# A change to a kernel

A Trainium2 kernel in raw Bass. Each change is traced through the code before it is run; then its result is given, and at the end why.

## The inputs

From the reference program:

~~~python
D_MODEL = 1024
BATCH = 1
SEQ = 1024
DEPTH = 1
DEC_BATCH = 8
DEC_SEQ = 4
PAST_LEN = 1024
PAGE_SIZE = 128
MLA_HEADS = 8
MLA_NOPE = 64
MLA_ROPE = 32
MLA_V = 64
MLA_Q_LORA = 256
MLA_KV_LORA = 128
MLA_SCALE = (MLA_NOPE + MLA_ROPE) ** -0.5
Q_BLOCK = 128
RET_HEADS = 4
RET_DK = 128
RET_DV = 128
RET_CHUNK = 128
N_EXPERTS = 64
N_GROUPS = 8
TOPK_GROUPS = 4
TOP_K = 6
EXPERT_FF = 256
SHARED_FF = 256
ROUTED_SCALE = 2.5
MOE_BLOCK = 128
ROPE_BASE = 10000.0
LN_EPS = 1e-5
RMS_EPS = 1e-6
DEEPNORM_ALPHA = (2 * DEPTH) ** 0.25
DEEPNORM_BETA = (8 * DEPTH) ** -0.25
IN_SPLITS = (MLA_Q_LORA, MLA_KV_LORA, MLA_ROPE, RET_HEADS * RET_DK, RET_HEADS * RET_DK,
             RET_HEADS * RET_DV, RET_HEADS * RET_DV, D_MODEL, D_MODEL)
IN_WIDTH = sum(IN_SPLITS)
kernel_name = 'hybrid_mla_retention_moe_deepnorm_step'
~~~

The reference program's inputs, by name, type and shape:

~~~text
x_prompt: float32 [1, 1024, 1024]
x_sample: float32 [8, 4, 1024]
cache_ckv: float32 [80, 128, 128]
cache_krope: float32 [80, 128, 32]
state_ret: float32 [8, 4, 128, 128]
page_table: int32 [8, 8]
w_in: float32 [1024, 4512]
q_norm_g: float32 [256]
w_q_up: float32 [256, 768]
kv_norm_g: float32 [128]
w_uk: float32 [128, 512]
w_uv: float32 [128, 512]
ret_gn_g: float32 [512]
w_mla_o: float32 [512, 1024]
w_ret_o: float32 [512, 1024]
w_out: float32 [1024, 1024]
ln1_g: float32 [1024]
ln1_b: float32 [1024]
w_router: float32 [1024, 64]
router_bias: float32 [64]
w_exp_gate: float32 [64, 1024, 256]
w_exp_up: float32 [64, 1024, 256]
w_exp_down: float32 [64, 256, 1024]
w_sh_gate: float32 [1024, 256]
w_sh_up: float32 [1024, 256]
w_sh_down: float32 [256, 1024]
ln2_g: float32 [1024]
ln2_b: float32 [1024]
~~~

## The kernel

This version passes the check below. Parts that the changes do not touch are left out, as marked.

~~~python
from contextlib import ExitStack
import concourse.bass as bass
from concourse import mybir
ALU = mybir.AluOpType
ACT = mybir.ActivationFunctionType
F32 = mybir.dt.float32
F32R = mybir.dt.float32r
I32 = mybir.dt.int32
BF16 = mybir.dt.bfloat16
U32 = mybir.dt.uint32
AX = mybir.AxisListType
P = 128
D = 1024
KD = D // P
NT = 9
TOK = NT * P
# ... lines 17 to 20 left out
XT = 1056
# ... lines 22 to 24 left out
S = 1024
# ... lines 26 to 28 left out
NE, TOPK, FF = 64, 6, 256
# ... lines 30 to 36 left out
SCALE = (NOPE + ROPE) ** -0.5
QCH = ((0, 512), (512, 512), (1024, 128))
LAST_ORDER = range(NT)
NS = DB * DQ
# ... lines 41 to 45 left out
def project(nc, passed, banks, x_hi, x_lo, gw_sb, gw_in, gates, rot, rot_in, a_rot, ident, id_in, a_ident, xT, w_in, w_gate, proj):
    with ExitStack() as ctx:
        sb = lambda n, s, d=F32: ctx.enter_context(nc.sbuf_tensor(n, s, d))
        sem = lambda n: ctx.enter_context(nc.semaphore(n))
# ... lines 50 to 69 left out
        x_in = [sem(f"x_in{i}") for i in range(4)]
# ... lines 71 to 84 left out
        def _(sp):
# ... lines 86 to 97 left out
            with sp.Fori(0, NCHUNK // 2 - 1) as r:
                for c in range(2):
                    split, by_dve, by_act = sp.snap(r * 4 + (2 * c + 2)), sp.snap(r * 8 + (4 + 4 * c)), sp.snap(r * 8 + (4 + 4 * c))
# ... lines 101 to 270 left out
def attention(nc, passed, banks, cq_at, mixT, oT, pages, early, ident, ckv, krp, nxt, a, proj, retT, gateT):
    with ExitStack() as ctx:
        sb = lambda n, s, d=F32: ctx.enter_context(nc.sbuf_tensor("t_" + n, s, d))
        sem = lambda n: nc.alloc_semaphore("t_" + n)
# ... lines 275 to 337 left out
        after = lambda m: first[m] + n_groups(m)
# ... lines 339 to 345 left out
        def blocks(m, g):
# ... lines 347 to 443 left out
        def _(dve):
# ... lines 445 to 484 left out
            def softmax_max(m):
# ... lines 486 to 501 left out
                own = s[:, :, i * P:(i + 1) * P]
# ... lines 503 to 619 left out
        def _(pe):
# ... lines 621 to 714 left out
            def values(m):
# ... lines 716 to 723 left out
                last = 4 * c + 3
# ... lines 725 to 776 left out
def retention(nc, passed, banks, x_hi, x_lo, gw_sb, gw_in, first, rot, rot_in, ident, id_in, ckv, krp, a, proj, retT, gateT, out_ret_p, out_ret_s, out_ckv_p, out_ckv_s, out_kr_p, out_kr_s):
    with ExitStack() as ctx:
        sb = lambda n, s, d=F32: ctx.enter_context(nc.sbuf_tensor("r_" + n, s, d))
        sem = lambda n: nc.alloc_semaphore("r_" + n)
# ... lines 781 to 818 left out
        on = sb("on", [P, NT, P])
# ... lines 820 to 839 left out
        def _(sp):
# ... lines 841 to 850 left out
            def raw(i, h):
                x, ready = ((raw_q, rq_in), (raw_k, rk_in), (raw_v, rv_in))[i]
# ... lines 853 to 946 left out
        def _(dve):
            v = nc.vector
            cos, sin = rot[:, 0], rot[:, 1]
            def split(n):
                if n < NCH:
                    dve.wait_ge(gw_rounded, n + 1)
                    v.tensor_tensor(gw_lo[:, n % 2], gw_sb[:, n % 2], gw_hi[:, n % 2].bitcast(F32), ALU.subtract).then_inc(gw_split, 1)
# ... lines 954 to 1146 left out
        def _(pe):
# ... lines 1148 to 1174 left out
            for h in range(HR):
# ... lines 1176 to 1227 left out
                out_s = ps[4][0:NS, P:2 * P]
# ... lines 1229 to 1270 left out
def mixing(nc, passed, mixT, oT, pages, nxt, wo, wo1_in, a, gateT, tok_list):
    with ExitStack() as ctx:
        sb = lambda n, s, d=F32: ctx.enter_context(nc.sbuf_tensor("x_" + n, s, d))
        sem = lambda n: nc.alloc_semaphore("x_" + n)
# ... lines 1275 to 1323 left out
        def _(act):
            s_ = nc.scalar
            def weights(j, q):
                act.wait_ge(w_in_s[j % 2], 16 * (j // 2) + 16)
                act.wait_ge(b_done, 3 * max(j - 1, 0))
                s_.copy(w_hi[:, j % 2, 4 * q:4 * q + 4], w_raw[:, j % 2, 4 * q:4 * q + 4]).then_inc(w_hi_ok, 1)
            weights(0, 1)
            act.wait_ge(r_in, 64)
            for k in range(4):
                s_.copy(rT_hi[:, k], r_raw[:, k]).then_inc(r_hi_ok, 1)
            weights(1, 0)
            for k in range(4):
                s_.copy(oT_hi[:, k], oT[:, k]).then_inc(o_hi_ok, 1)
# ... lines 1337 to 1340 left out
            for k in range(KD):
                s_.copy(wo_hi[:, k], wo_raw[:, k]).then_inc(wo_hi_ok, 1)
# ... lines 1343 to 1446 left out
def trunk(nc, passed, begun, parts, mixT, ident, early, wo_parts, m_parts, wb, gu_in, ready, pages, wo1_in, w_d, d_in, acc_in, a, h_rows, tok_list, meta):
    with ExitStack() as ctx:
        sb = lambda n, s, d=F32: ctx.enter_context(nc.sbuf_tensor("m_" + n, s, d))
        sem = lambda n: nc.alloc_semaphore("m_" + n)
        G = 3
        xg, list_g, list_s, g_idx, x_in_e, lists_ok, g_ok, w_tok, slot_c, entry, listed = ready
# ... lines 1453 to 1503 left out
        T = ctx.enter_context(nc.psum_tensor("m_T", [P, 2, 512], F32))
        RK = ctx.enter_context(nc.psum_tensor("m_RK", [P, 2, 512], F32))
        R, K = RK[:, 0, :], RK[:, 1, :]
        (w_in_s, c_in, x_in, pl, wo1_hi_ok, wo1_lo_ok, m_hi_ok, m_lo_ok, y_done, z_ok, st, var_ok, rstd_ok,
         scaled, h_ok, h_out, turned, hT_ok, r_done, sc_ok, rt, rt_alone, rk_done, tot_done, slot_ok, gu_done, sgg_ok, a1_ok, act_ok,
         bk, meta_out, built, l_done, y_raw, up_done) = [sem(n) for n in (
# ... lines 1510 to 1512 left out
        x_in_s = [sem(f"x_in{s}") for s in range(3)]
        h_out_s = [sem(f"h_out{s}") for s in range(3)]
        strips_ok = sem("strips_ok")
        low_ok = sem("low_ok")
# ... lines 1517 to 1529 left out
        def _(sp):
# ... lines 1531 to 1547 left out
            for t in range(NT):
                sp.wait_ge(h_ok, t + 1)
                sp.dma_start(h_rows[tok(t), :], z[0:n_of(t), t % 3, :]).then_inc(h_out_s[t % 3], 16)
# ... lines 1551 to 1554 left out
            for t in range(2):
                sp.dma_start(early[:, t * D:(t + 1) * D], h_rows[tok(t), :]).then_inc(acc_in[t], 16)
            sp.wait_ge(bk, BK_STEPS)
            sp.dma_start(meta[0:P, :], meta_i[:]).then_inc(meta_out, 16)
            sp.dma_start(meta[P:P + 1, 0:1], nblk_i[0:1, :]).then_inc(meta_out, 16)
            sp.wait_ge(up_done, 3)
            sp.wait_ge(r_done, NT)
            for s in range(4):
                sp.dma_start(w_d[:, s].rearrange("p k n -> p (k n)"), a["w_exp_dn"][s]).then_inc(d_in[s], 16)
            sp.wait_ge(meta_out, 32)
        @block.gpsimd
        def _(pool):
# ... lines 1567 to 1577 left out
            def listing(t):
                for k in range(TOPK):
                    g.indirect_dma_start(tok_list, bass.IndirectOffsetOnAxis(ap=slot_c[:, t, k:k + 1], axis=0), entry[:, t, k, :], None).then_inc(listed, 16)
# ... lines 1581 to 1587 left out
            for s in range(4):
                pool.wait_ge(g_ok, s + 1)
                g.indirect_dma_start(xg[s][:], None, h_rows, bass.IndirectOffsetOnAxis(ap=g_idx[s][:, 0:1], axis=0), bounds_check=XT - 1, oob_is_err=False).then_inc(x_in_e[s], 16)
        @block.scalar
        def _(act):
            s_ = nc.scalar
            def rounded(t):
                n = n_of(t)
                act.wait_ge(y_done, max(t - 1, 0))
                s_.copy(m_hi[:, t % 2, :, 0:n], mixT[:, :, tok(t)]).then_inc(m_hi_ok, 1)
            def evac(t):
                n = n_of(t)
                act.wait_ge(m_lo_ok, min(t + 1, NT - 1))
                for q in range(2):
                    act.wait_ge(turned, 2 * t + q + 1)
                    s_.copy(hT[:, 4 * q:4 * q + 4, tok(t)], T[:, q, :].rearrange("p (k n) -> p k n", k=4)[:, :, 0:n]).then_inc(hT_ok, 1)
# ... lines 1604 to 1613 left out
            def kept(e):
                act.wait_ge(x_turned, 2 * e + 2)
                s_.copy(xT[:, e].rearrange("p k n -> p (k n)"), Y[1][:].rearrange("p q n -> p (q n)")).then_inc(xT_act, 1)
# ... lines 1617 to 1619 left out
            for n in range(KD):
                k = (n + 4) % KD
                s_.copy(wo1_hi[:, k], w_gu[:, k]).then_inc(wo1_hi_ok, 1)
# ... lines 1623 to 1630 left out
            for g in range(4):
                s_.copy(hb[0:NS, 0, 256 * g:256 * (g + 1)], Y[0][32 * g:32 * g + NS, 0, 0:256]).then_inc(strips_ok, 1)
            for s in range(4):
                act.dma_start(wb[s][:].rearrange("p q k n -> p (q k n)"), a["w_exp_gu"][s]).then_inc(gu_in[s], 16)
# ... lines 1635 to 1645 left out
            act.wait_ge(gu_in[2], 16)
            for j in range(4):
                s_.copy(half_hi[:, :, 2 * j:2 * j + 2, :], wb[2][:, :, 2 * j:2 * j + 2, :]).then_inc(w_hi_ok, 1)
# ... lines 1649 to 1651 left out
        def _(dve):
# ... lines 1653 to 1657 left out
            def statistics(t):
# ... lines 1659 to 1669 left out
                v.bn_stats(bst[0:n, t, 6:12], z[0:n, s, 512:D]).then_inc(st, 1)
# ... lines 1671 to 1736 left out
            def place(b):
# ... lines 1738 to 1753 left out
                if b == NT // G - 1:
                    last, ranks_last = slot[:, G - 1, :], r6[:, G - 1, :]
                    v.scalar_tensor_tensor(last.unsqueeze(1), last.unsqueeze(1), valid[:, NT - 1:NT], dump[:, NT - 1, :].unsqueeze(1), ALU.mult, ALU.add).then_inc(rt_alone, 1)
# ... lines 1757 to 1761 left out
            def build(b):
# ... lines 1763 to 1767 left out
                v.tensor_tensor(ranked[:], iota[:].unsqueeze(1).broadcast_to([P, G * TOPK, P]),
                                r6[:].rearrange("p t k -> p (t k)").unsqueeze(2).broadcast_to([P, G * TOPK, P]), ALU.is_equal).then_inc(built, 1)
                for d in range(2):
                    v.tensor_tensor(placed[:, :, d, :], oh[:], place_l[:, d, T0 * TOPK:(T0 + G) * TOPK].unsqueeze(2).broadcast_to([P, G * TOPK, NE]), ALU.mult).then_inc(built, 1)
# ... lines 1772 to 1859 left out
            for j in range(4):
                dve.wait_ge(w_hi_ok, j + 1)
                at_k = slice(2 * j, 2 * j + 2)
                v.tensor_tensor(w_lo[2][:, :, at_k, :], wb[2][:, :, at_k, :], half_hi[:, :, at_k, :].bitcast(F32), ALU.subtract).then_inc(w_lo_ok, 1)
        @block.tensor
        def _(pe):
# ... lines 1866 to 1975 left out
            for j in range(G * TOPK):
# ... lines 1977 to 1980 left out
            def turn_x(e):
                pe.wait_ge(x_in_e[e], 16)
                for q in range(2):
                    for k in range(4):
                        mm = t_.transpose(Y[1][:, q, k * P:(k + 1) * P], xg[e][:, (4 * q + k) * P:(4 * q + k + 1) * P], ident[:])
# ... lines 1986 to 1988 left out
            pe.wait_ge(gu_in[0], 16)
            pe.wait_ge(xT_act, 1)
            pe.wait_ge(a1_ok, 3)
            for k in range(KD):
                if k == 4:
# ... lines 1994 to 2000 stand in the diff
        W = 4
        xg, list_g, list_s, g_idx, x_in, lists_ok, g_ok, w_tok, slot_c, entry, listed = ready
        shared_aT, w_sd = shared
        w_gu = wb
        GX, xT, x_turned, xT_act, xT_dve, gu_done, w_hi_ok, w_lo_ok = begun
        xT_hi, xT_lo, half_hi, y_sb, w_lo = parts
# ... lines 2007 to 2009 left out
        act_s = sb("act_s", [P, 2, FF])
        aT = sb("aT", [P, 2, 2, P])
        w_hi_at = nc.sbuf_base
# ... lines 2013 to 2019 stand in the diff
        g2, b2 = ln2[:, 0, :], ln2[:, 1, :]
        S = [*GX, YS, AS]
        w_small = sb("w_small", [P, 2])
        diag_small = sb("diag_small", [P, 2, NS])
        w_part = sb("w_part", [P, NT, TOPK])
        sums = sb("sums", [P, NT, 2])
        shift = sb("shift", [P, NT])
        var = sb("var", [P, NT])
        rstd = sb("rstd", [P, NT])
        mhalf = sb("mhalf", [P, 1])
# ... lines 2030 to 2042 stand in the diff
            "over_in over_clear s_ok sig_ok a1_ok "
            "act_ok a_turned aT_ok d_done y_act y_dve".split()]
        block = ctx.enter_context(nc.Block())
        def wait_alone(eng, s, value):
            eng.wait_ge(s, value)
            eng.sem_inc(passed, 1)
        def quads(eng):
            return eng.value_load(meta[P:P + 1, 0:1], min_val=1, max_val=OVER // W)
        def number(eng, b, field, top):
            return eng.value_load(meta[bass.ds(b, 1), field:field + 1], min_val=0, max_val=top)
# ... lines 2053 to 2058 left out
        def _(sp):
            def gate_up(e, s):
                one = slice(e, e + 1) if isinstance(e, int) else bass.ds(e, 1)
                sp.dma_start(w_gu[s][:].rearrange("p q k n -> p (q k n)"), a["w_exp_gu"][one].rearrange("a p n -> p (a n)")).then_inc(gu_in[s], 16)
            def down(e, s):
                one = slice(e, e + 1) if isinstance(e, int) else bass.ds(e, 1)
                sp.dma_start(w_d[:, s].rearrange("p k n -> p (k n)"), a["w_exp_dn"][one].rearrange("a p n -> p (a n)")).then_inc(d_in[s], 16)
# ... lines 2066 to 2072 left out
            def overflow_list(b):
                first = number(sp, b, 1, LIST - P)
                sp.dma_start(over[:, bass.ds(b, 1), :].rearrange("p o two -> p (o two)"), tok_list[bass.ds(first, P), :]).then_inc(over_in, 16)
            for s in range(W):
                refill(1, s, W + s)
            sp.wait_ge(listed, 16 * TOPK * NT)
# ... lines 2079 to 2091 left out
                    refill(r, s, number(sp, sp.snap(r * W + (s - NE + W)), 0, NE - 1))
            r = sp.snap(more + (NE // W - 1))
            for s in range(W):
                refill(r, s, NE - W + s)
# ... lines 2096 to 2109 stand in the diff
            def weights_read(s):
# ... lines 2111 to 2166 stand in the diff
                    sp.dma_start(out_p[t * P:(t + 1) * P, :], acc[t][:]).then_inc(o_out, 16)
                else:
                    sp.dma_start(out_s, acc[t][0:NS]).then_inc(o_out, 16)
            sp.wait_ge(o_out, 16 * NT)
        @block.gpsimd
        def _(pool):
# ... lines 2173 to 2176 left out
            def gather(j, s, n_turned):
                wait_alone(pool, g_ok, j)
                wait_alone(pool, x_turned, n_turned)
                g.indirect_dma_start(xg[s][:], None, h_rows, bass.IndirectOffsetOnAxis(ap=g_idx[s][:, 0:1], axis=0), bounds_check=XT - 1, oob_is_err=False).then_inc(x_in[s], 16)
            def put_rows(n, c, s):
                pool.wait_ge(y_act, n)
                wait_alone(pool, y_dve, n)
                g.indirect_dma_start(y_rows, bass.IndirectOffsetOnAxis(ap=s_idx[s][:, 0:1], axis=0), y_sb[:, c, :], None, bounds_check=8 * XT - 1, oob_is_err=False).then_inc(y_out[c], 16)
            def listing(t):
                for k in range(TOPK):
                    g.indirect_dma_start(tok_list, bass.IndirectOffsetOnAxis(ap=slot_c[:, t, k:k + 1], axis=0), entry[:, t, k, :], None).then_inc(listed, 16)
# ... lines 2188 to 2190 left out
                    listing(NT - 2 + s)
                if s >= 2:
                    put_rows(s - 1, s % 2, s - 2)
            with pool.Fori(1, more + (NE // W - 1)) as r:
# ... lines 2195 to 2200 stand in the diff
            pool.wait_ge(pl, 1)
            for i, t in enumerate(LAST_ORDER):
                n = rows(t)
                pool.wait_ge(var_ok, i + 1)
                g.tensor_tensor(rstd[0:n, t:t + 1], var[0:n, t:t + 1], mhalf[0:n], ALU.pow).then_inc(rstd_ok, 1)
        @block.scalar
        def _(act):
# ... lines 2208 to 2211 left out
            def turned_act(n, c):
                act.wait_ge(a_turned, n)
                s_.copy(aT[:, c].rearrange("p k n -> p (k n)"), A[:, 0:2 * P]).then_inc(aT_ok, 1)
            def turned(n, c):
                act.wait_ge(x_turned, n)
                s_.copy(xT_hi[:, c].rearrange("p k n -> p (k n)"), GX[1][:].rearrange("p q n -> p (q n)")).then_inc(xT_act, 1)
            def rounded(s, n_in, c, part):
                act.wait_ge(gu_in[s], n_in)
                for j in (2 * part, 2 * part + 1):
                    s_.copy(w_hi[c][:, :, 2 * j:2 * j + 2, :], w_gu[s][:, :, 2 * j:2 * j + 2, :]).then_inc(w_hi_ok, 1)
            def kept(n, c, stored):
# ... lines 2223 to 2225 left out
                s_.copy(y_sb[:, c, 0:512], Y[0][:]).then_inc(y_act, 1)
            gate(1, 0)
            for s in range(1, W):
                turned(2 * s + 4, 1 - s % 2)
                for part in range(2):
                    if s >= 2:
                        if part == 0:
                            kept(s - 1, s % 2, None)
                        rounded((s + 1) % W, 16 if s < W - 1 else 32, 1 - s % 2, part)
                    if part == 0:
                        turned_act(s, 1 - s % 2)
                gate(s + 1, s % 2)
            more = quads(act)
            def four(r, last=False):
                for s in range(W):
                    c, n_in = s % 2, at(act, r, 16, 16 if s < W - 1 else 32)
                    if not (last and s == W - 1):
                        turned(at(act, r, 2 * W, 2 * s + 4), 1 - c)
                    kept(at(act, r, W, s - 1), c, at(act, r, 8 * W, 16 * (s // 2) - 16))
                    if not (last and s == W - 1):
                        rounded((s + 1) % W, n_in, 1 - c, 0)
                    turned_act(at(act, r, W, s), 1 - c)
                    if not (last and s == W - 1):
                        rounded((s + 1) % W, n_in, 1 - c, 1)
                    gate(at(act, r, W, s + 1), c)
            with act.Fori(1, more + (NE // W - 1)) as r:
                four(r)
            four(act.snap(more + (NE // W - 1)), last=True)
            r = act.snap(more + NE // W)
# ... lines 2255 to 2263 stand in the diff
                act.wait_ge(shift_ok, i + 1)
                act.wait_ge(sq_ok, i)
                s_.activation(junk[0:n, 2], acc[t][0:n], ACT.Square, bias=shift[0:n, t:t + 1], accum_out=sums[0:n, t, 1:2]).then_inc(sq_ok, 1)
            for i in range(NT):
                squares(i)
        @block.vector
        def _(dve):
            v = nc.vector
            n_added, tile_added = [0], {}
            def take(j, s, n_in):
                dve.wait_ge(x_in[s], n_in)
# ... lines 2275 to 2292 left out
            def kept(n, c):
                dve.wait_ge(d_done, n)
                dve.wait_ge(s_ok, n)
                v.tensor_copy(y_sb[:, c, 512:D], Y[1][:]).then_inc(y_dve, 1)
# ... lines 2297 to 2307 left out
            def four(r, last=False):
                for s in range(W):
                    c = s % 2
                    if not last:
                        take(at(dve, r, W, s + 4), s, at(dve, r, 16, 16))
                    if not (last and s == W - 1):
# ... lines 2314 to 2317 left out
                    if not (last and s == W - 1):
                        residue(at(dve, r, W, s), (s + 1) % W, 1 - c)
                    if last and s == W - 2:
                        small_weights()
                    if last and s == W - 1:
                        for t, k in ((0, 5), (1, 4), (1, 5)):
                            add_row(t, k)
                    gated(at(dve, r, W, s + 1), c)
# ... lines 2326 to 2344 stand in the diff
                    own = slice(NS * (k % 4), NS * (k % 4 + 1))
                    dve.wait_ge(small_w_ok, k + 1)
                    v.tensor_scalar(diag_small[own, k // 4, :], ident[own, own], w_small[own, k // 4:k // 4 + 1], None, ALU.mult).then_inc(small_ok, 1)
            with dve.Fori(1, NE // W - 2) as r:
# ... lines 2349 to 2359 left out
                four(r)
            v.tensor_scalar(w_part[:], w_tok[:], 1.0 / ALPHA, None, ALU.mult).then_inc(part_ok, 1)
            for k in range(TOPK):
                own = slice(NS * (k % 4), NS * (k % 4 + 1))
# ... lines 2364 to 2378 stand in the diff
                dve.wait_ge(pe_done, i + 1)
                if t in tile_added:
                    dve.wait_ge(added, tile_added[t])
                else:
                    dve.wait_ge(acc_in[t], 16)
                v.scalar_tensor_tensor(acc[t][0:n], acc[t][0:n], ALPHA, S[i % 4][0:n].rearrange("p c n -> p (c n)"), ALU.mult, ALU.add, accum_out=sums[0:n, t, 0:1]).then_inc(joined, 1)
            def mean(i):
# ... lines 2386 to 2388 left out
                v.tensor_scalar(shift[0:n, t:t + 1], sums[0:n, t, 0:1], -1.0 / D, None, ALU.mult).then_inc(shift_ok, 1)
            def variance(i):
# ... lines 2391 to 2393 left out
                v.tensor_scalar(var[0:n, t:t + 1], sums[0:n, t, 1:2], 1.0 / D, LN_EPS, ALU.mult, ALU.add).then_inc(var_ok, 1)
            def gain(i):
# ... lines 2396 to 2398 left out
                v.scalar_tensor_tensor(acc[t][0:n], acc[t][0:n], shift[0:n, t:t + 1], g2[0:n], ALU.add, ALU.mult).then_inc(gained, 1)
            def scaled(i):
                t = LAST_ORDER[i]
                n = rows(t)
# ... lines 2403 to 2416 stand in the diff
                mean(i)
                scaled(i - 1)
            join(NT - 1)
            mean(NT - 1)
# ... lines 2421 to 2425 left out
        def _(pe):
            t_ = nc.tensor
            def turn(s, n_in, n_free):
                pe.wait_ge(x_in[s], n_in)
                if n_free is not None:
                    pe.wait_ge(xT_dve, n_free)
                for q in range(2):
                    for k in range(4):
                        mm = t_.transpose(T[q][:, k * P:(k + 1) * P], xg[s][:, (4 * q + k) * P:(4 * q + k + 1) * P], ident[:])
                    mm.then_inc(x_turned, 1)
            def down(n, c, s, n_in, n_free):
                pe.wait_ge(d_in[s], n_in)
# ... lines 2438 to 2462 left out
            pe.wait_ge(gu_in[1], 16)
# ... lines 2464 to 2475 left out
            def four(r, last=False):
                for s in range(W):
# ... lines 2478 to 2480 left out
                    if not (last and s >= 2):
# ... lines 2482 to 2484 left out
            four(pe.snap(more + (NE // W - 1)), last=True)
# ... lines 2486 to 2488 left out
            def shared_down(i):
                t = LAST_ORDER[i]
                n = rows(t)
                if i >= 4:
                    pe.wait_ge(joined, i - 3)
                for c in range(2):
                    for k in range(2):
# ... lines 2496 to 2516 stand in the diff
            shared_down(3)
            pe.wait_ge(y_act, at(pe, r, W, 0))
            pe.wait_ge(y_dve, at(pe, r, W, 0))
# ... lines 2520 to 2529 left out
def program(nc, a, o):
# ... lines 2531 to 2534 left out
    gateT = dram("gateT", (2 * D, XT))
    h_rows = dram("h_rows", (XT, D))
    y_rows = dram("y_rows", (8 * TOK, D))
# ... lines 2538 to 2545 stand in the diff
        banks = front.enter_context(nc.psum_tensor("banks", [P, 8, 512], F32))
        ident = whole.enter_context(nc.sbuf_tensor("ident", [P, P], F32))
        early = whole.enter_context(nc.sbuf_tensor("early", [P, 2 * D], F32))
        ckv = early[:, 0:NT * KVL].rearrange("p (t c) -> p t c", t=NT)
        krp = early[:, NT * KVL:NT * (KVL + NOPE + ROPE)].rearrange("p (t c) -> p t c", t=NT)
        with (nc.sbuf_tensor("x_hi", [P, KD, XT], F32R) as x_hi, nc.sbuf_tensor("x_lo", [P, KD, XT], F32R) as x_lo,
              nc.sbuf_tensor("gw_sb", [P, 2, KD, P], F32) as gw_sb, nc.sbuf_tensor("gw_hi", [P, 2, KD, P], F32R) as gw_hi,
              nc.sbuf_tensor("gw_lo", [P, 2, KD, P], F32R) as gw_lo, nc.sbuf_tensor("rot", [P, 2, NT, 64], F32) as rot):
            gates = (gw_hi, gw_lo, [banks[:, 0, :], banks[:, 1, :]], gw_rounded, gw_split, g_mm)
            project(nc, passed, banks, x_hi, x_lo, gw_sb, gw_in, gates, rot, rot_in, a["rope64"], ident, id_in, a["ident"], a["xT"], a["w_in"], a["w_gate"], proj)
            with nc.cleanup_on_exit():
                cq_at = retention(nc, passed, banks, x_hi, x_lo, gw_sb, gw_in, gates, rot, rot_in, ident, id_in, ckv, krp, a, proj, retT, gateT, o["ret_p"], o["ret_s"],
                          o["ckv_p"], o["ckv_s"], o["kr_p"], o["kr_s"])
        mix_at = nc.sbuf_base
        with nc.sbuf_tensor("mixT", [P, KD, XT], F32) as mixT, ExitStack() as ctx:
            oT = mixT[:, 4:8, :]
            pages_at = nc.sbuf_base
            pages = ctx.enter_context(nc.sbuf_tensor("pages", [P, 9216], F32))
            w_d = mixT[:].rearrange("p k t -> p (k t)")[:, 0:8 * D].rearrange("p (s k n) -> p s k n", s=4, k=2)
# ... lines 2565 to 2569 left out
            wo, wb, m_parts, xg = [], [], [], []
            acc_at = nc.sbuf_base
            def halves(c):
                for part in ("hi", "lo"):
                    at = nc.sbuf_base
                    wo.append(ctx.enter_context(nc.sbuf_tensor(f"wo{c}_{part}", [P, KD, 512], F32R)))
# ... lines 2576 to 2580 left out
            for part in ("hi", "lo"):
                at = nc.sbuf_base
                m_parts.append(ctx.enter_context(nc.sbuf_tensor(f"m_{part}", [P, 2, KD, P], F32R)))
                for q in range(2):
                    xg.append(nc.alloc_sbuf_tensor_at(f"xg{len(xg)}", [P, D], F32, offset=at + 4 * D * q))
            lists_at = nc.sbuf_base - 4 * 4 * D
            parts_at = nc.sbuf_base
            m_parts.append(ctx.enter_context(nc.sbuf_tensor("z_rows", [P, 3, D], F32)))
            strips_at = nc.sbuf_base
            m_parts.append(ctx.enter_context(nc.sbuf_tensor("strips", [P, 3, D], F32)))
            m_parts.append(nc.alloc_sbuf_tensor_at("ranked", [P, 3 * TOPK, P], BF16, offset=strips_at))
            m_parts.append(nc.alloc_sbuf_tensor_at("placed", [P, 3 * TOPK, 2, NE], BF16, offset=lists_at))
            parts = (nc.alloc_sbuf_tensor_at("xT_hi", [P, 2, KD, P], F32R, offset=pages_at),
                     nc.alloc_sbuf_tensor_at("xT_lo", [P, 2, KD, P], F32R, offset=parts_at + 4 * 4 * D),
                     nc.alloc_sbuf_tensor_at("half_hi", [P, 2, KD, FF], F32R, offset=parts_at),
                     pages[:, 2 * D:4 * D].rearrange("p (c n) -> p c n", c=2),
                     [nc.alloc_sbuf_tensor_at(f"w_lo{q}", [P, 2, KD, FF], F32R, offset=acc_at + 16 * D * q) for q in range(4)])
            late = nc.alloc_sbuf_tensor_at("acc", [P, NT, D], F32, offset=mix_at)
# ... lines 2599 to 2607 stand in the diff
            list_g = ctx.enter_context(nc.sbuf_tensor("list_g", [P, NE + OVER + 4], U32))
            list_s = ctx.enter_context(nc.sbuf_tensor("list_s", [P, NE + OVER + 4], U32))
            g_idx = [ctx.enter_context(nc.sbuf_tensor(f"g_idx{s}", [P, 1], U32)) for s in range(4)]
            ready = (xg, list_g, list_s, g_idx, x_in, lists_ok, g_ok, w_tok, slot_c, entry, listed)
            shared = (pages[:, 6144:6144 + 2 * XT].rearrange("p (k n) -> p k n", k=2), pages[:, 4096:4096 + 2 * D].rearrange("p (k n) -> p k n", k=2))
            GX = [ctx.enter_context(nc.psum_tensor(n, [P, 2, 512], F32)) for n in ("e_G", "e_T")]
# ... lines 2614 to 2620 stand in the diff
    x = np.concatenate([i["x_prompt"].reshape(1024, D), i["x_sample"].reshape(32, D), np.zeros((96, D), f)])
    pos = np.concatenate([np.arange(S), np.tile(PAST + np.arange(DQ), DB), np.zeros(96)]).astype(f)
    def angles(half):
        inv = f(10000.0) ** (-np.arange(half, dtype=f) / f(half))
        ang = pos[:, None] * inv[None, :]
        return np.cos(ang).astype(f), np.sin(ang).astype(f)
    def rows(c, s):
        return np.stack([c, s]).reshape(2, NT, P, -1).transpose(2, 0, 1, 3).reshape(P, -1)
# ... lines 2629 to 2632 left out
    wq = np.concatenate([wq[:, :, 0:NOPE].reshape(QL, 4, P), np.stack([straight, swapped], axis=2).reshape(QL, 4, P)], axis=1)
# ... lines 2634 to 2640 left out
    same = np.kron(np.eye(DB), np.ones((DQ, DQ)))
# ... lines 2642 to 2658 left out
    h = {
# ... lines 2660 to 2663 left out
        "rope_q": np.stack([np.tile(np.concatenate(two), (4, 1))[:, 0:XT] for two in ((c16.T, c16.T), (-s16.T, s16.T))]) * f(SCALE),
# ... lines 2665 to 2702 left out
~~~

## The check

Each version is built for the chip and then run in the instruction-level simulator with its race detector on. The run must end, and the outputs must be finite and agree with the reference within bounds. A version can fail by a data race, a semaphore race, a deadlock, NaN or inf, wrong values, a read of memory that it has not written, or a refusal by the build. The simulator fills memory that was never written with NaN and refuses most reads of bytes that still belong to an earlier tile.

## Change 1, to the kernel above

~~~diff
--- before.py
+++ after.py
@@ -1994,7 +1994,7 @@
                     turn_x(1)
                 mm = t_.matmul(Y[0][:, 0, :], xT[:, 0, k, :], wb[0][:, :, k, :], start=k == 0, stop=k == KD - 1)
             mm.then_inc(e_gu_done, 1)
-def experts(nc, passed, begun, parts, acc_in, acc, pair_in, pairs, diag, junk, shared, ident, wb, gu_in, ready, w_d, d_in, ln2, ln2_in, a, h_rows, tok_list, meta, y_rows, out_p, out_s):
+def experts(nc, passed, begun, parts, acc_in, acc, pair_in, pairs, stack_in, stacks, w_stack, small_rows, junk, shared, ident, wb, gu_in, ready, w_d, d_in, ln2, ln2_in, a, h_rows, tok_list, meta, y_rows, out_p, out_s):
     with ExitStack() as ctx:
         sb = lambda n, s, d=F32: ctx.enter_context(nc.sbuf_tensor("e_" + n, s, d))
         sem = lambda n: ctx.enter_context(nc.semaphore("e_" + n))
@@ -2013,7 +2013,7 @@
         w_hi = (half_hi, sb("w_hi", [P, 2, KD, FF], F32R))
         T = [GX[1][:, i, :] for i in range(2)]
         G = [GX[0][:, i, :] for i in range(2)]
-        pairs = pairs + [nc.alloc_sbuf_tensor_at(f"pair{12 + q}", [P, 2, D], F32, offset=w_hi_at + 8 * D * q) for q in range(2)]
+        stacks = stacks + [nc.alloc_sbuf_tensor_at("stack6", [P, 4, D], F32, offset=w_hi_at)]
         AS = ctx.enter_context(nc.psum_tensor("e_A", [P, 2, 512], F32))
         YS = ctx.enter_context(nc.psum_tensor("e_Y", [P, 2, 512], F32))
         A, Y = AS[:, 0, :], [YS[:, i, :] for i in range(2)]
@@ -2030,13 +2030,10 @@
         small_w_ok, small_ok, pl, diag_ok, part_ok, pe_done, added, joined, shift_ok, sq_ok, var_ok, rstd_ok, gained, out_ok, o_out = [
             sem(n) for n in "small_w_ok small_ok pl diag_ok part_ok pe_done added joined shift_ok sq_ok var_ok rstd_ok gained out_ok o_out".split()]
         rows = lambda t: P if t < NT - 1 else NS
-        SMALL = 10
-        place_of = {(0, 2): (0, 1), (1, 2): (1, 1), (2, 2): (8, 1), (3, 2): (2, 1), (4, 2): (3, 1), (5, 2): (9, 1), (6, 2): (4, 1), (7, 2): (5, 1),
-                    (0, 1): (11, 1), (1, 1): (6, 1), (2, 1): (7, 1), (3, 1): (12, 1), (4, 1): (13, 1), (5, 1): (0, 2), (6, 1): (1, 2), (7, 1): (8, 2),
-                    (0, 0): (2, 2), (1, 0): (13, 2), (2, 0): (0, 3), (3, 0): (1, 3), (4, 0): (2, 3), (5, 0): (11, 2), (6, 0): (6, 2), (7, 0): (7, 2)}
-        ON_PE = [(t, 1 if t < 4 else 2, t) for t in range(NT - 1)] + [(NT - 2, 1, NT - 1)]
-        ADD_ORDER = [(t, 2) for t in range(4)] + [(t, 1) for t in range(4, NT - 2)] + [(t, 0) for t in range(NT - 1)]
-        added_at = lambda t, j: 2 * ADD_ORDER.index((t, j)) + 2
+        stack_of = [(5, 1), (3, 1), (6, 1), (0, 1), (4, 1), (1, 1), (2, 1), (5, 2)]
+        ident4 = sb("ident4", [P, NS])
+        w_quarter = sb("w_quarter", [P, NT - 1, 4])
+        quarter_ok, stacked_ok, small_in = [sem(n) for n in "quarter_ok stacked_ok small_in".split()]
         y_out = [sem(f"y_out{c}") for c in range(2)]
         (over_in, over_clear, s_ok, sig_ok, a1_ok,
          act_ok, a_turned, aT_ok, d_done, y_act, y_dve) = [sem(n) for n in
@@ -2096,14 +2093,15 @@
             def h_tile(t):
                 n = P if t < NT - 1 else NS
                 sp.dma_start(acc[t][0:n], h_rows[t * P:t * P + n, :]).then_inc(acc_in[t], 16)
-            def pair(t, j):
-                u = place_of[t, j][0]
-                sp.dma_start(pairs[u][:].rearrange("p k n -> p (k n)"),
-                             y_rows.rearrange("(t k) n -> t (k n)", k=8)[t * P:(t + 1) * P, 2 * j * D:2 * (j + 1) * D]).then_inc(pair_in[u], 16)
-            def small_pair(j):
+            def pair(t):
+                sp.dma_start(pairs[t][:].rearrange("p k n -> p (k n)"),
+                             y_rows.rearrange("(t k) n -> t (k n)", k=8)[t * P:(t + 1) * P, 4 * D:6 * D]).then_inc(pair_in[t], 16)
+            def stack(t, j):
+                b = stack_of[t][0]
                 for k in (2 * j, 2 * j + 1):
-                    sp.dma_start(pairs[SMALL][NS * (k % 4):NS * (k % 4 + 1), k // 4, :],
-                                 y_rows.rearrange("(t k) n -> t k n", k=8)[(NT - 1) * P:(NT - 1) * P + NS, k, :]).then_inc(pair_in[SMALL], 16)
+                    sp.dma_start(stacks[b][NS * k:NS * (k + 1)], y_rows.rearrange("(t k) n -> t k n", k=8)[t * P:(t + 1) * P, k, :].rearrange("(g p) n -> p g n", p=NS)).then_inc(stack_in[b], 16)
+            def small(k):
+                sp.dma_start(small_rows[k // 4][NS * (k % 4):NS * (k % 4 + 1)], y_rows.rearrange("(t k) n -> t k n", k=8)[(NT - 1) * P:(NT - 1) * P + NS, k, :]).then_inc(small_in, 16)
             def rows_written(n):
                 for c in range(2):
                     wait_alone(sp, y_out[c], sp.snap(more * (8 * W) + 8 * n))
@@ -2111,56 +2109,60 @@
                 wait_alone(sp, gu_done, sp.snap(more * W + (NE - W + s + 1)))
             def down_read(s):
                 wait_alone(sp, d_done, sp.snap(more * W + (NE - W + s + 1)))
-            def pair_after(t, j, t_before, j_before):
-                sp.wait_ge(added, added_at(t_before, j_before))
-                pair(t, j)
+            def pair_added(t):
+                sp.wait_ge(added, 2 * t + 2)
             weights_read(0)
             rows_written(NE - W)
-            pair(0, 2)
-            pair(1, 2)
+            pair(0)
+            pair(1)
             wait_alone(sp, x_turned, sp.snap(more * (2 * W) + 2 * (NE - W + 2)))
-            pair(2, 2)
+            pair(2)
             weights_read(1)
-            pair(3, 2)
-            pair(4, 2)
+            pair(4)
+            pair(5)
             down_read(0)
             h_tile(2)
             h_tile(3)
             wait_alone(sp, x_turned, sp.snap(more * (2 * W) + 2 * NE))
-            pair(5, 2)
+            pair(3)
             weights_read(2)
-            pair(6, 2)
-            pair(7, 2)
-            small_pair(2)
+            pair(6)
+            pair(7)
             down_read(1)
             h_tile(4)
             h_tile(5)
             rows_written(NE - W + 2)
-            pair(0, 1)
+            stack(0, 1)
             weights_read(3)
-            for t in range(1, 5):
-                pair(t, 1)
+            stack(1, 1)
+            stack(2, 1)
             down_read(2)
             h_tile(6)
             h_tile(7)
-            pair_after(5, 1, 0, 2)
-            pair_after(6, 1, 1, 2)
+            pair_added(1)
+            stack(3, 1)
+            pair_added(3)
+            stack(4, 1)
+            rows_written(NE)
+            stack(0, 0)
+            stack(1, 0)
             down_read(3)
             sp.dma_start(g2, a["ln2_g"].partition_broadcast(P)).then_inc(ln2_in, 16)
             sp.dma_start(b2, a["ln2_b"].partition_broadcast(P)).then_inc(ln2_in, 16)
-            rows_written(NE)
-            pair_after(0, 0, 3, 2)
-            pair_after(1, 0, 4, 1)
-            pair_after(2, 0, 5, 1)
-            pair_after(3, 0, 6, 1)
+            for t in (2, 3, 4):
+                stack(t, 0)
+            pair_added(5)
+            stack(5, 1)
+            stack(5, 0)
+            pair_added(7)
+            stack(6, 1)
+            stack(6, 0)
+            sp.wait_ge(pe_done, 1)
+            stack(7, 1)
+            stack(7, 0)
             h_tile(NT - 1)
-            small_pair(1)
-            small_pair(0)
-            pair_after(7, 1, 2, 2)
-            pair_after(4, 0, 0, 0)
-            for t in (5, 6, 7):
-                sp.wait_ge(pe_done, 1 if t == 5 else t - 4)
-                pair(t, 0)
+            for k in range(TOPK):
+                small(k)
             for i, t in enumerate(LAST_ORDER):
                 sp.wait_ge(out_ok, i + 1)
                 if t < NT - 1:
@@ -2195,6 +2197,11 @@
                 for s in range(W):
                     gather(at(pool, r, W, s + 5), s, at(pool, r, 2 * W, 2 * s + 2))
                     put_rows(at(pool, r, W, s - 1), s % 2, (s - 2) % W)
+            for k in range(4):
+                own = slice(NS * k, NS * (k + 1))
+                g.tensor_copy(ident4[own], ident[own, own]).then_inc(quarter_ok, 1)
+                for q in range(4):
+                    g.tensor_copy(w_quarter[own, :, q], w_tok[NS * q:NS * (q + 1), 0:NT - 1, k]).then_inc(quarter_ok, 1)
             r = pool.snap(more + (NE // W - 1))
             for s in range(W + 2):
                 put_rows(at(pool, r, W, s - 1), s % 2, (s - 2) % W)
@@ -2255,9 +2262,6 @@
             kept(at(act, r, W, -1), 0, at(act, r, 8 * W, -16))
             turned_act(at(act, r, W, 0), 1)
             kept(at(act, r, W, 0), 1, at(act, r, 8 * W, -16))
-            for t, j, at_diag in ON_PE:
-                for k in range(2):
-                    s_.activation(diag[at_diag][:, k, :], ident[:], ACT.Copy, scale=w_tok[:, t, 2 * j + k:2 * j + k + 1]).then_inc(diag_ok, 1)
             def squares(i):
                 t = LAST_ORDER[i]
                 n = rows(t)
@@ -2326,19 +2330,22 @@
                     if last and s == 1:
                         add_row(0, 4)
             def add_row(t, k):
-                u, use = place_of[t, k // 2]
-                assert ADD_ORDER[n_added[0] // 2] == (t, k // 2) and n_added[0] % 2 == k % 2
+                assert (t, k) == (n_added[0] // 2, 4 + n_added[0] % 2)
                 if t not in tile_added:
                     dve.wait_ge(acc_in[t], 16)
                 else:
                     dve.wait_ge(added, tile_added[t])
-                dve.wait_ge(pair_in[u], 16 * use)
-                v.scalar_tensor_tensor(acc[t][:], pairs[u][:, k % 2, :], w_part[:, t, k:k + 1], acc[t][:], ALU.mult, ALU.add).then_inc(added, 1)
+                dve.wait_ge(pair_in[t], 16)
+                v.scalar_tensor_tensor(acc[t][:], pairs[t][:, k % 2, :], w_part[:, t, k:k + 1], acc[t][:], ALU.mult, ALU.add).then_inc(added, 1)
                 n_added[0] += 1
                 tile_added[t] = n_added[0]
-            def add(t, j):
-                add_row(t, 2 * j)
-                add_row(t, 2 * j + 1)
+            def add(t):
+                add_row(t, 4)
+                add_row(t, 5)
+            def stacked_weights():
+                dve.wait_ge(quarter_ok, 20)
+                v.tensor_tensor(w_stack[:].rearrange("p t q n -> p (t q) n"), ident4[:].unsqueeze(1).broadcast_to([P, 4 * (NT - 1), NS]),
+                                w_quarter[:].rearrange("p t q -> p (t q)").unsqueeze(2).broadcast_to([P, 4 * (NT - 1), NS]), ALU.mult).then_inc(stacked_ok, 1)
             def small_weights():
                 dve.wait_ge(part_ok, 1)
                 for k in range(TOPK):
@@ -2364,15 +2371,16 @@
                 v.tensor_copy(w_small[own, k // 4:k // 4 + 1], w_tok[0:NS, NT - 1, k:k + 1]).then_inc(small_w_ok, 1)
             four(dve.snap(more + (NE // W - 1)), last=True)
             r = dve.snap(more + NE // W)
-            add_row(2, 4)
+            stacked_weights()
             wait_alone(dve, y_out[0], at(dve, r, 8 * W, -16))
             take_out(at(dve, r, W, -2), 2)
             kept(at(dve, r, W, -1), 0)
-            for t, k in ((2, 5), (3, 4), (3, 5)):
+            for t, k in ((2, 4), (2, 5), (3, 4)):
                 add_row(t, k)
             wait_alone(dve, y_out[1], at(dve, r, 8 * W, -16))
             take_out(at(dve, r, W, -1), 3)
             kept(at(dve, r, W, 0), 1)
+            add_row(3, 5)
             def join(i):
                 t = LAST_ORDER[i]
                 n = rows(t)
@@ -2403,14 +2411,12 @@
                 dve.wait_ge(rstd_ok, i + 1)
                 dve.wait_ge(gained, i + 1)
                 v.scalar_tensor_tensor(acc[t][0:n], acc[t][0:n], rstd[0:n, t:t + 1], b2[0:n], ALU.mult, ALU.add).then_inc(out_ok, 1)
-            for t in range(4, NT - 2):
-                add(t, 1)
-            add(0, 0)
+            for t in range(4, NT - 1):
+                add(t)
             join(0)
             mean(0)
             dve.wait_ge(ln2_in, 32)
             for i in range(1, NT - 1):
-                add(i, 0)
                 variance(i - 1)
                 gain(i - 1)
                 join(i)
@@ -2496,21 +2502,19 @@
                         t_.matmul(S[i % 4][0:n, c, :], shared_aT[:, k, t * P:t * P + n], w_sd[:, k, c * 512:(c + 1) * 512], start=k == 0, stop=False)
             def routed_small():
                 pe.wait_ge(small_ok, TOPK)
-                pe.wait_ge(pair_in[SMALL], 16 * TOPK)
+                pe.wait_ge(small_in, 16 * TOPK)
                 for q, n in enumerate((P, P // 2)):
                     for c in range(2):
-                        mm = t_.matmul(S[(NT - 1) % 4][0:NS, c, :], diag_small[0:n, q, :], pairs[SMALL][0:n, q, c * 512:(c + 1) * 512], start=False, stop=q == 1)
+                        mm = t_.matmul(S[(NT - 1) % 4][0:NS, c, :], diag_small[0:n, q, :], small_rows[q][0:n, c * 512:(c + 1) * 512], start=False, stop=q == 1)
                 mm.then_inc(pe_done, 1)
             def routed(i):
                 t = LAST_ORDER[i]
-                of_tile = [(j, at_diag) for tile, j, at_diag in ON_PE if tile == t]
-                for j, at_diag in of_tile:
-                    u, use = place_of[t, j]
-                    pe.wait_ge(diag_ok, 2 * at_diag + 2)
-                    pe.wait_ge(pair_in[u], 16 * use)
-                    for k in range(2):
-                        for c in range(2):
-                            mm = t_.matmul(S[i % 4][:, c, :], diag[at_diag][:, k, :], pairs[u][:, k, c * 512:(c + 1) * 512], start=False, stop=k == 1 and (j, at_diag) == of_tile[-1])
+                b, use = stack_of[t]
+                pe.wait_ge(stacked_ok, 1)
+                pe.wait_ge(stack_in[b], 64 * use)
+                for c in range(2):
+                    for q in range(4):
+                        mm = t_.matmul(S[i % 4][NS * q:NS * (q + 1), c, :], w_stack[:, t, q, :], stacks[b][:, q, c * 512:(c + 1) * 512], start=False, stop=True)
                 mm.then_inc(pe_done, 1)
             shared_down(0)
             shared_down(1)
@@ -2538,8 +2542,8 @@
     tok_list = dram("tok_list", (LIST, 2))
     meta = dram("meta", (P + 1, 2), I32)
     with nc.semaphore("passed") as passed, ExitStack() as whole:
-        gw_in, gu_in, x_in, pair_in, d_in, w_mix_in = [[whole.enter_context(nc.semaphore(f"{n}{s}")) for s in range(c)] for n, c in
-                                      (("gw_in", 2), ("gu_in", 4), ("x_in_e", 4), ("pair_in", 14), ("d_in", 4), ("w_mix_in", 2))]
+        gw_in, gu_in, x_in, pair_in, stack_in, d_in, w_mix_in = [[whole.enter_context(nc.semaphore(f"{n}{s}")) for s in range(c)] for n, c in
+                                      (("gw_in", 2), ("gu_in", 4), ("x_in_e", 4), ("pair_in", 8), ("stack_in", 7), ("d_in", 4), ("w_mix_in", 2))]
         acc_in = [whole.enter_context(nc.semaphore(f"acc_in{t}")) for t in range(NT)]
         id_in, lists_ok, g_ok, listed, gw_rounded, gw_split, g_mm, rot_in, r_in, sg0_in, wo1_in, ln2_in, x_turned, xT_act, xT_dve, gu_done, w_hi_ok, w_lo_ok = [whole.enter_context(nc.semaphore(n)) for n in "id_in lists_ok g_ok listed gw_rounded gw_split g_mm rot_in r_in sg0_in wo1_in ln2_in x_turned xT_act xT_dve e_gu_done w_hi_ok w_lo_ok".split()]
         front = whole.enter_context(ExitStack())
@@ -2599,9 +2603,10 @@
             acc = [early[:, 0:D], early[:, D:2 * D]] + [late[:, q, :] for q in (0, 1, 2, 3, 4, 5, 8)]
             ln2 = late[:, 6:8, :]
             junk = nc.alloc_sbuf_tensor_at("junk", [P, 3, D], F32, offset=mix_at + 4 * NT * D)
-            pairs = [nc.alloc_sbuf_tensor_at(f"pair{u}", [P, 2, D], F32, offset=acc_at + 8 * D * u) for u in range(12)]
-            diag = [nc.alloc_sbuf_tensor_at(f"diag{t}", [P, 2, P], F32, offset=parts_at + 4 * 4 * D + 8 * P * t) for t in range(NT - 1)]
-            diag.append(nc.alloc_sbuf_tensor_at("diag8", [P, 2, P], F32, offset=pages_at + 4 * D))
+            pairs = [nc.alloc_sbuf_tensor_at(f"pair{t}", [P, 2, D], F32, offset=acc_at + 8 * D * u) for t, u in enumerate((0, 1, 8, 9, 2, 3, 4, 5))]
+            stacks = [nc.alloc_sbuf_tensor_at(f"stack{b}", [P, 4, D], F32, offset=acc_at + 16 * D * b) for b in range(6)]
+            w_stack = nc.alloc_sbuf_tensor_at("w_stack", [P, NT - 1, 4, NS], F32, offset=parts_at + 16 * D)
+            small_rows = [nc.alloc_sbuf_tensor_at("small_rows0", [P, D], F32, offset=parts_at + 20 * D), nc.alloc_sbuf_tensor_at("small_rows1", [P, D], F32, offset=pages_at + 4 * D)]
             w_tok = ctx.enter_context(nc.sbuf_tensor("w_tok", [P, NT, TOPK], F32))
             slot_c = ctx.enter_context(nc.sbuf_tensor("slot_c", [P, NT, TOPK], U32))
             entry = ctx.enter_context(nc.sbuf_tensor("entry", [P, NT, TOPK, 2], F32))
@@ -2614,7 +2619,7 @@
             begun = (GX, pages[:, 0:2 * D].rearrange("p (c k n) -> p c k n", c=2, k=KD), x_turned, xT_act, xT_dve, gu_done, w_hi_ok, w_lo_ok)
             with nc.cleanup_on_exit():
                 trunk(nc, passed, begun, parts, mixT, ident, early, wo, m_parts, wb, gu_in, ready, pages, wo1_in, w_d, d_in, acc_in, a, h_rows, tok_list, meta)
-            experts(nc, passed, begun, parts, acc_in, acc, pair_in, pairs, diag, junk, shared, ident, wb, gu_in, ready, w_d, d_in, ln2, ln2_in, a, h_rows, tok_list, meta, y_rows, o["y_p"], o["y_s"])
+            experts(nc, passed, begun, parts, acc_in, acc, pair_in, pairs, stack_in, stacks, w_stack, small_rows, junk, shared, ident, wb, gu_in, ready, w_d, d_in, ln2, ln2_in, a, h_rows, tok_list, meta, y_rows, o["y_p"], o["y_s"])
 def host_arrays(i):
     import numpy as np
     f = np.float32
~~~

### Trace

**Step 1. The hunks.**
- `experts` gains `stack_in, stacks, w_stack, small_rows` and loses `diag`. The definition and the call list them in the same order.
- `stack6` `[P,4,D]` replaces pairs 12 and 13 over `w_hi`.
- `stack_of`, `ident4`, `w_quarter` and three semaphores arrive. `place_of`, `ON_PE` and `added_at` go.
- The SP queue issues `pair(t)` (k=4,5), `stack(t,j)` (k=0..3) and `small(k)` in a new order.
- Pool makes 20 small copies. ACT loses its diagonals.
- DVE builds `w_stack` and adds only k=4,5, tiles 0 to 7 in order.
- PE `routed` runs eight M=32 matmuls per tile.
- `program` gives the new offsets and semaphores.

**Step 2. Map of the bytes, relative to `acc_at`.** A stack is 4·1024·4 = 16 KiB. Stacks 0..3 cover 0..64 KiB, which are `w_lo0..3`. `m_hi` and `m_lo` are 8 KiB each and carry four `xg` tiles. The old waits for u8, u9 and for u10, u11 agree with `xg` at 64..80 KiB and `parts_at` at 80 KiB. Stack 4 is therefore the `xg` area, and stack 5 is `half_hi` (80..96 KiB). Pairs by tile sit at u = 0,1,8,9,2,3,4,5: tiles 0,1 in stack 0, tiles 4,5 in stack 1, tiles 6,7 in stack 2, tiles 2,3 in stack 4.

**Step 3. Is each area free when SP fills it?**
- `pair(0)`, `pair(1)` follow `weights_read(0)`. `pair(2)` (xg 0,1) follows x_turned 2(NE-W+2). `pair(4)`, `pair(5)` follow `weights_read(1)`. `pair(3)` follows x_turned 2·NE. `pair(6)`, `pair(7)` follow `weights_read(2)`.
- `stack(0,1)` goes to stack 5. ACT's last fill of `w_hi[0]` is slot 2 (s=1, 1-c=0), read before `weights_read(2)` passes.
- `stack(1,1)` uses slot 3 and `stack(2,1)` uses `w_hi[1]`, whose last fill is slot 3. Both follow `weights_read(3)`.
- `stack(3,1)` takes stack 0 after `added >= 4`. Adds 1..4 are tiles 0 and 1, exactly its former contents.
- `stack(4,1)` takes stack 4 after `added >= 8`. Adds 5..8 are tiles 2 and 3.
- `stack(5,·)` takes stack 1 after 12, and `stack(6,·)` stack 2 after 16. Adds 9..16 are tiles 4..7.
- `stack(7,·)` reuses stack 5 after `pe_done >= 1`, which follows the matmuls of tile 0, the only earlier reader.
Every reuse has a wait on the right reader.

**Step 4. Are the rows of `y_rows` written?** The old order read k=4,5 after NE-W experts, k=2,3 after NE-W+2 and k=0,1 after NE. The new one keeps those classes: all `stack(t,1)` follow `rows_written(NE-W+2)`, and `stack(0,0)` comes after `rows_written(NE)`. The first `stack(·,0)` stands below that line, so none is early.

**Step 5. Do the counts of `stack_in` distinguish the uses?** `stack(t,j)` issues two DMAs, +32; both j give 64. `routed` waits for `64 * use`. For b=5, use 1 is the full 64, and the next increments start only after `pe_done 1`; use 2 is 128. Since each wait is for everything outstanding, a partial completion cannot satisfy it. `small_in` waits for 96, all six DMAs.

**Step 6. Does the earlier `rows_written(NE)` make a cycle?** It needs the last `put_rows`, hence DVE `kept(at(dve, r, W, 0), 1)`. Before that DVE does adds (2,4), (2,5), (3,4), needing `pair_in[2]`, `pair_in[3]`, `acc_in[2]` and `acc_in[3]`, all issued above. `pair_added(3)` needs (3,5), which DVE does right after that `kept`, and that `kept` needs PE's last down product, not a later SP line. `pair_added(7)` needs `add(4..7)`, placed before `join(0)`; their pairs and h tiles are already issued. `pe_done 1` needs `stack(0,1)` and `stack(0,0)`, issued before it. Tile 7 and `small` follow, with no wait back on `out_ok`. The order drains.

The assertion `(t, k) == (n_added[0] // 2, 4 + n_added[0] % 2)` sees (0,4), (0,5), (1,4), (1,5), (2,4), (2,5), (3,4), (3,5), then tiles 4..7. It holds.

**Step 7. Pool copies.** Per k there is one `ident4` copy and four of `w_quarter`, so 4·5 = 20, equal to the DVE wait. Shapes: `[32,32]` from `ident[own, own]`, and `[32,8]` from `w_tok[32q:32q+32, 0:8, k]`. All operands are SBUF. Input and output start in different quadrants when q≠k; the passing DVE line for `w_small` moves partitions likewise, but for Pool the Trainium skill does not say whether such a shift is refused. A risk remains. No copy reads another's output, so the page "GPSIMD Engine Reference" and its warning about unordered cores do not bite. `w_tok` was finished in the trunk, and Pool has by then waited on `g_ok` many times. The copies precede the last puts and have no wait of their own. No cycle arises.

**Step 8. The algebra.** `w_stack[32k+p, t, q, n]` is δ(p,n)·`w_tok[32q+p, t, k]`. `stack` puts token 32g+p of row k at partition 32k+p, slot g. The product for q gives row n as Σ over k=0..3 of w·y for token 32q+n. Together with k=4,5 through `w_part` (w/ALPHA, later times ALPHA), all six terms enter once with the right scale. The broadcast shapes are both `[P,32,32]`, in t-then-q order.

**Step 9. PSUM.** Output partitions start at 0, 32, 64, 96, legal column tiles for M=32; K=128 is one row tile. `shared_down` opened the bank with `start=k == 0` on all 128 rows, so every quadrant has its bits set and `start=False` adds, as the page "PSUM — Partial Sum Buffer" describes. No new start flag clears anything. `stop=True` has no effect on the sum.

**Step 10. `w_stack` and `small_rows`.** `w_stack` is 8·4·32·4 = 4 KiB at parts+16 KiB, over `xT_lo[0]`; `small_rows0` is the next 4 KiB, over `xT_lo[1]`. DVE writes `w_stack` after `gated` of the final expert, which must see the finished gate/up sums and so the end of PE's reads of `xT_lo`; its wait lines are left out. PE reads it behind `stacked_ok`.

Does `small_rows1` strike `junk`? mixT is 33792 bytes, so `small_rows1` lies at mix_at+37888..41984. `junk` begins at 36864 and its third row at 45056; `squares` writes only `junk[0:n, 2]`. `acc[8]` ends at 36864, and `y_sb` starts at 41984. The rows touch but do not overlap. Its former contents, `xT_hi[1]`, are finished by `pe_done 1`. k=4,5 fill partitions 0..63, the `P // 2` that is read.

**Step 11. What removal took away.** ACT's diagonals carried no wait for `squares`. `squares` overwrites part of `y_sb`; `shift_ok` follows `join(0)`, `pe_done 1` and `stack(0,0)`, which follows `rows_written(NE)`. That chain survives. SBUF grows by 256 bytes per partition and the semaphores by four; neither total can be formed.

**Step 12. Weighing.** No fault was found. The riskiest new access is the refill of stack 5 for tile 7, closed by `sp.wait_ge(pe_done, 1)`; next is the write of `w_stack` over `xT_lo`, closed by the last `gated`. What remains is a refusal of Pool's partition-shifting copies or of the small growth in space. The forecast is that the version will pass.

Verdict before the run: it passes the check (chance of passing: 80 in 100).

### Result

The version failed with a data race.

~~~text
RaceCondition: Serialization hazard (Pool instruction with Q7 core 2 reading SBUF partitions 32-47 then Pool instruction with Q7 core 0 reading SBUF partitions 32-47): the earlier instruction completes at semaphore $200 >= 496 and engine Pool has only waited for $200 >= 480 when the current instruction issues; two Q7 cores both reading, or both writing, the same 16 SBUF partitions at the same time can corrupt data and hang the Pool engine (seen on trn2 hardware). Make the Pool engine wait for the earlier instruction's completion before it issues the current one.
Earlier instruction:
I-11517 :  PL DMACopy out=[dt.float32@d_y_rows_set:[[1024, 9216], [1, 1024]]] in=[dt.float32@pages_set+2048:[[9216, 128], [1, 1024]], dt.uint32@e_s_idx0_set:[[1, 128], [1, 1]], R[Pool_val_8447_11515]] queue=qPoolDynamic mode=Copy oob_is_err=False cce_op=AluOpType.bypass single_packet=False ant_dge_precooked=False  update:S[e_y_out0]+=16
Current instruction:
I-11543 :  PL TensorCopy out=[dt.float32@e_w_quarter_set+1:[[32, 32], [4, 8]]] in=[dt.float32@w_tok_set+1728:[[54, 32], [6, 8]]]  update:S[e_quarter_ok]++1
~~~

## Trying a fix

`put_rows` reads its indices in `s_idx[0]` from partition 0, so core 2 serves partitions 32-47. The first `w_quarter` copy with k=0, q=1 starts its input at partition 32 (1728 = 32·54), where cores are counted from the operand's start, so core 0 serves them. Pool had waited for $200 (`e_y_out0`) only to 480, not 496. The added Pool loop set this off; disjoint data does not excuse it. Inputs at 64 and 96, and the `ident4` copies with k>0, carry the same slip, and the next `put_rows` meets the copies unwaited. A repair must order both sides or take the copies off Pool. DVE suits: it already reads `w_tok` and `ident`, shifts partitions for `w_small`, and is the only consumer.

~~~diff
--- before.py
+++ after.py
@@ -2198,9 +2198,4 @@
                     gather(at(pool, r, W, s + 5), s, at(pool, r, 2 * W, 2 * s + 2))
                     put_rows(at(pool, r, W, s - 1), s % 2, (s - 2) % W)
-            for k in range(4):
-                own = slice(NS * k, NS * (k + 1))
-                g.tensor_copy(ident4[own], ident[own, own]).then_inc(quarter_ok, 1)
-                for q in range(4):
-                    g.tensor_copy(w_quarter[own, :, q], w_tok[NS * q:NS * (q + 1), 0:NT - 1, k]).then_inc(quarter_ok, 1)
             r = pool.snap(more + (NE // W - 1))
             for s in range(W + 2):
@@ -2344,4 +2339,9 @@
                 add_row(t, 5)
             def stacked_weights():
+                for k in range(4):
+                    own = slice(NS * k, NS * (k + 1))
+                    v.tensor_copy(ident4[own], ident[own, own]).then_inc(quarter_ok, 1)
+                    for q in range(4):
+                        v.tensor_copy(w_quarter[own, :, q], w_tok[NS * q:NS * (q + 1), 0:NT - 1, k]).then_inc(quarter_ok, 1)
                 dve.wait_ge(quarter_ok, 20)
                 v.tensor_tensor(w_stack[:].rearrange("p t q n -> p (t q) n"), ident4[:].unsqueeze(1).broadcast_to([P, 4 * (NT - 1), NS]),
~~~

Pool then runs no instruction in the printed tail that starts off partition 0, so both sides of the hazard vanish. DVE makes the same 20 increments before its own wait for 20, which also orders `w_stack` behind the copies; each copy has one input, and no new cycle or space arises. The remaining risk is a fault that the early stop hid: `w_stack` over `xT_lo`, or the four column tiles in `routed`. Both look ordered, so a pass is likelier. Chance of passing: 77 in 100.

The patched version passed the check.

The run confirms that the Pool copies were the fault and that no hidden one stops the check; the patched version was not run on a chip. The patch cures the fault. It gives up the overlap of the 20 copies with DVE's work, since they now stand in DVE's queue before its last `kept` calls. ACT, which read `ident` and `w_tok` for the old diagonals, is another place, if it issues the copies early enough for DVE's wait.

## Why change 1 failed

What decides the case is how cores are assigned to partitions. A Pool compute instruction counts its Q7 cores from the operand's start partition; that is a settled fact, beyond the start-0 map of the page "GPSIMD Engine Reference". Two instructions may therefore put different cores on the same 16 partitions, although no data passes between them. Before the change, the compute that is printed for Pool, the `rstd` instruction, started at partition 0 like the index reads, so the cores agreed.

The failing version was not run on a chip.

The trace in hindsight. Step 7 went wrong. It looked only for data dependence among the copies: "No copy reads another's output, so the page "GPSIMD Engine Reference" and its warning about unordered cores do not bite." It did not compare the copies with their Pool neighbours, the scatters before and after, and it assigned no cores to partitions.

The printed code gave enough, with the rule on the start partition. `put_rows` takes a 128-partition index and waits on `y_act` and `y_dve`, not on its own `y_out`. The copies have no wait and start at `NS * q` with q up to 3. Placing core 0 at each start shows it at partitions 32, 64 and 96, which cores 2, 4 and 6 serve in the scatter.

Step 12 ranked a build refusal as the remaining Pool risk, but the check stopped at the race instead. The orders of steps 3, 5 and 6 hold in the patched version, whose run passed.

To carry over. When compute is added to Pool, write down which Q7 core takes which 16 partitions, counted from each operand's start. Compare that with every earlier Pool instruction not yet waited for, indirect DMAs and their index reads included, even where no data passes between them. Where two different cores would both read, or both write, the same 16 partitions, Pool must wait for the earlier instruction's completion first.
